# A change to a kernel

A Trainium2 kernel in raw Bass. Each change is traced through the code before it is run; then its result is given, and at the end why.

## The inputs

From the reference program:

~~~python
D_MODEL = 1024
BATCH = 1
SEQ = 1024
DEPTH = 2
DEC_BATCH = 8
DEC_SEQ = 16
PAST_LEN = 128
CHUNK = 64
N_MIXERS = 2
N_A = (DEPTH + 1) // 2
N_B = DEPTH // 2
H_A = 4
DK = D_MODEL // (2 * H_A)
DV = D_MODEL // H_A
QK_W = H_A * DK
V_W = H_A * DV
A_PROJ = 2 * QK_W + 2 * V_W + 2 * H_A
GATE_CAP = 15.0
F_BIAS = 3.0
MLP_CHUNK = 128
G_B = 4
MLP_INNER = 2 * D_MODEL
DG = MLP_INNER // G_B
D_FF = -(-8 * D_MODEL // (3 * 256)) * 256
EPS = 1e-6
kernel_name = 'hybrid_mlstm_chunkmlp_stream_step'
_drawn_inputs = setup_inputs
def setup_inputs(seed: int = 0) -> dict:
    key = jax.random.key(seed)
    ks = jax.random.split(key, 24)
    f32 = jnp.float32
    nrm = lambda k, s, sc: jax.random.normal(k, s, f32) * sc
    a_b_gate = jnp.concatenate([
        nrm(ks[8], (N_A, H_A), 0.1),
        F_BIAS + nrm(ks[9], (N_A, H_A), 0.5)], axis=-1)
    return {
        'x_prompt': nrm(ks[0], (BATCH, SEQ, D_MODEL), 1.0),
        'x_sample': nrm(ks[1], (DEC_BATCH, DEC_SEQ, D_MODEL), 1.0),
        'state_C': nrm(ks[2], (DEC_BATCH, N_A, H_A, DV, DK), 0.1),
        'state_n': nrm(ks[3], (DEC_BATCH, N_A, H_A, DK), 0.5),
        'state_m': nrm(ks[4], (DEC_BATCH, N_A, H_A), 0.5),
        'g_mix': 1.0 + nrm(ks[5], (DEPTH, D_MODEL), 0.02),
        'g_ffn': 1.0 + nrm(ks[6], (DEPTH, D_MODEL), 0.02),
        'g_final': 1.0 + nrm(ks[7], (D_MODEL,), 0.02),
        'a_w_in': nrm(ks[10], (N_A, D_MODEL, A_PROJ), D_MODEL ** -0.5),
        'a_b_gate': a_b_gate,
        'a_g_out': 1.0 + nrm(ks[11], (N_A, V_W), 0.02),
        'a_w_out': nrm(ks[12], (N_A, V_W, D_MODEL), V_W ** -0.5),
        'b_w_in': nrm(ks[13], (N_B, D_MODEL, 2 * MLP_INNER), D_MODEL ** -0.5),
        'b_g_v': 1.0 + nrm(ks[14], (N_B, MLP_INNER), 0.02),
        'b_w_s': nrm(ks[15], (N_B, G_B, MLP_CHUNK, MLP_CHUNK), MLP_CHUNK ** -0.5),
        'b_b_s': 1.0 + nrm(ks[16], (N_B, G_B, MLP_CHUNK), 0.02),
        'b_w_out': nrm(ks[17], (N_B, MLP_INNER, D_MODEL), MLP_INNER ** -0.5),
        'f_w_gu': nrm(ks[18], (DEPTH, D_MODEL, 2 * D_FF), D_MODEL ** -0.5),
        'f_w_down': nrm(ks[19], (DEPTH, D_FF, D_MODEL), D_FF ** -0.5),
    }
def setup_inputs(seed=0):
    import zlib
    import numpy as np
    out = dict(_drawn_inputs(seed))
    spreads = {}
    factors = {'g_ffn': 2.974, 'g_final': 2.865, 'a_g_out': 4.658, 'b_g_v': 2.786, 'b_b_s': 5.418}
    for name, (base, spread) in spreads.items():
        noise = np.random.default_rng([zlib.crc32(name.encode()), seed]).standard_normal(out[name].shape)
        drawn = base * np.exp(spread * noise) if base else spread * noise
        out[name] = __import__('jax').numpy.asarray(drawn.astype(out[name].dtype))
    for name, factor in factors.items():
        out[name] = (out[name] * factor).astype(out[name].dtype)
    return out
~~~

## The kernel

This version passes the check below. Parts that the changes do not touch are left out, as marked.

~~~python
from contextlib import ExitStack
import concourse.bass as bass
import concourse.mybir as mybir
from concourse.alu_op_type import AluOpType as ALU
ACT = mybir.ActivationFunctionType
F32 = mybir.dt.float32
F32R = mybir.dt.float32r
P = 128
D = 1024
KD = D // P
SEQ = 1024
DEC_B, DEC_S = 8, 16
NT = (SEQ + DEC_B * DEC_S) // P
NP = SEQ // P
TOK = NT * P
NG = 3
TG = TOK // NG
TPG = NT // NG
# ... lines 19 to 21 left out
CAP = 15.0
INNER = 2 * D
NF = INNER // P
# ... lines 25 to 30 left out
FREE_UNITS = 5
G_OUT, G_MIX, G_FFN, G_FINAL, G_V, G_ALL = 0, KD, 3 * KD, 5 * KD, 6 * KD, 6 * KD + NF
Q_A, Q_M, Q_WI, Q_EMT, Q_WS, Q_DECAY, NQ = 0, 1, 2, 3, 4, 5, 6
class WeightPhase:
    def __init__(self, before, iterations, slots, back):
        self.base = before.end if before else 0
        self.n, self.slots = len(slots), slots
        self.end = self.base + iterations * self.n
        self.back = back
    def count(self, i, u, add=0):
        return i * self.n + (self.base + u + add)
    def raw(self, u):
        return (self.base + u) % 2
    def loads(self, i, u):
        return i * (self.n // 2) + ((self.base + u) // 2 + 1)
# ... lines 46 to 54 stand in the diff
def block_of(h, q):
    return ((X_B11, X_B12), (X_B21, X_B22))[h][q % 2]
P1, P6, P5, P7, P2, P3, P4 = range(7)
# ... lines 58 to 63 left out
FIRST_GATE = [(0, 0), (1, 0), (0, 1), (1, 1), (0, 2), (0, 3), (1, 2), (1, 3)]
FIRST_UP = [(0, 1), (1, 1), (0, 3), (1, 3), (0, 0), (0, 2), (1, 0), (1, 2)]
LAST_GROUP = [0, 1, 2, 2]
# ... lines 67 to 73 stand in the diff
    return FINALS.index((s, o)) + 1
def step(i, each, add):
    return i * each + (add if type(i) is int else each + add)
def prepared(layer, i, pos):
    return step(i, N_POS, POS_LAYER * layer + pos + 1 - (N_POS - N_POS0 if type(i) is not int or i > 0 else 0))
def product(layer, i, kind, s):
    return step(i, 4, 4 * (N_FFN - 1) * layer - 4 + 2 * kind + s + 1)
def summed_left(layer, i, kind, n):
    return step(i, 8, 8 * (N_FFN - 1) * layer - 8 + 4 * kind + n)
def final_sum(layer, i, kind, s, n):
    return step(i, 12, 12 * (N_FFN - 1) * layer - 12 + 6 * kind + 3 * s + n + 1)
def loaded_raw(layer, i, which):
    return step(i, 48, 16 * (3 * N_FFN * layer + which + 1))
# ... lines 87 to 102 left out
def lo_done(n, g, k):
    return hi_done(n, g, k)
# ... lines 105 to 117 left out
def build(nc, x_prompt, x_sample, state_C, state_n, state_m, g_mix, g_ffn, g_final,
# ... lines 119 to 122 left out
    with ctx:
        def sb(name, shape, dt=F32, stack=ctx):
            return stack.enter_context(nc.sbuf_tensor(name, shape, dt))
        def sem(name):
            return ctx.enter_context(nc.semaphore(name))
        xT = sb("xT", [P, KD, TOK])
        w_raw = [sb(f"w_raw{r}", [P, KD, P]) for r in range(2)]
        w_hi = [sb(f"w_hi{s}", [P, KD, P], F32R) for s in range(3)]
        w_lo = [sb(f"w_lo{s}", [P, KD, P], F32R) for s in range(3)]
        ident = sb("ident", [P, P])
        ones = sb("ones", [P, P])
        gains = sb("gains", [P, G_ALL])
        r_tok = gains[:, 0:NT]
        tri = sb("tri", [P, P])
        tri_s = sb("tri_s", [P, P])
        eps_t = sb("eps_t", [P, 1])
        with ExitStack() as part:
            xn_hi = sb("xn_hi", [P, KD, TOK], F32R, part)
            xn_lo = sb("xn_lo", [P, KD, TOK], F32R, part)
# ... lines 142 to 148 left out
        with ExitStack() as part:
# ... lines 150 to 153 left out
            rstd_f = sb("rstd_f", [P, TOK], F32, part)
# ... lines 155 to 168 left out
        with ExitStack() as part:
            rstd_a = sb("rstd_a", [P, TOK], F32, part)
            hold_q = sb("hold_q", [P, TOK], F32, part)
            ssum_a = sb("ssum_a", [P, TOK], F32, part)
# ... lines 173 to 226 left out
        with ExitStack() as part:
            vs = sb("vs", [P, NT, NF, P], F32, part)
        with ExitStack() as part:
            p_lo = sb("p_lo", [P, NT, NF, P], F32R, part)
# ... lines 231 to 237 stand in the diff
            with ExitStack() as sub:
                w_s_smp = sb("w_s_smp", [P, G_B, P], F32, sub)
            t_b = sb("t_b", [P, 2, TG], F32, part)
            with ExitStack() as sub:
                mix = sb("mix", [P, 2, G_B, P], F32, sub)
            with ExitStack() as sub:
                rstd_b = sb("rstd_b", [P, TOK], F32, sub)
        t_tail = t_b[:, :, :].rearrange("p a t -> p (a t)")[:, G_B * P:2 * TG]
# ... lines 246 to 248 left out
        RQ = INNER // 4
        row_buf = [w_s_in[:, :, :].rearrange("p g s -> p (g s)"), t_b[:, :, :].rearrange("p a t -> p (a t)")[:, 0:RQ]]
        rstd_kept = nc.dram_tensor("rstd_kept", [1, TOK], F32, kind="Internal").ap()
        ps = [ctx.enter_context(nc.psum_tensor(f"ps{b}", [P, 512], F32)) for b in range(8)]
        def bank(b, n=TG):
            return ps[b % 8][:, 0:n]
# ... lines 255 to 261 left out
        raw_loaded = [sem("raw_loaded0"), sem("raw_loaded1")]
        raw_clear = sem("raw_clear")
        hi_split, split, used = sem("hi_split"), sem("units_split"), sem("units_used")
# ... lines 265 to 273 left out
        r_sum, r_root, r_ready = sem("r_sum"), sem("r_root"), sem("r_ready")
        y_sum, y_root, y_done = sem("y_sum"), sem("y_root"), sem("y_done")
        b_rstd_kept, b_rstd_back = sem("b_rstd_kept"), sem("b_rstd_back")
        n_full, n_hi, n_lo = sem("n_full"), sem("n_hi"), sem("n_lo")
# ... lines 278 to 293 left out
        g_silu = [sem(f"g_silu{x}") for x in range(2)]
        h_full = [sem(f"h_full{x}") for x in range(2)]
        h_his = [sem(f"h_his{x}") for x in range(2)]
# ... lines 297 to 304 stand in the diff
        ln_dve, ln_act = sem("ln_dve"), sem("ln_act")
        bv_stat = sem("bv_stat")
        mx_mm, mx_act, mx_dve = sem("mx_mm"), sem("mx_act"), sem("mx_dve")
# ... lines 308 to 311 left out
        bo_half, bo_mm, bo_add = sem("bo_half"), sem("bo_mm"), sem("bo_add")
        yt_pe, yt_act, yt_dve = sem("yt_pe"), sem("yt_act"), sem("yt_dve")
        block = ctx.enter_context(nc.Block())
        def tok(t, g):
# ... lines 316 to 321 stand in the diff
            half = pos % 2
            return t[W_TENSORS[layer][pos % 6 // 2]][:, KH * half:KH * (half + 1), :]
        def raw_half(c, half):
            return w_raw[c][:, KH * half:KH * (half + 1), :]
# ... lines 326 to 332 left out
        def _(sp):
            def load(phase, i, u, src, width=P):
                ahead = phase.count(i, u, -1)
                if type(ahead) is not int or ahead > 0:
                    sp.wait_ge(split, ahead)
                r = phase.raw(u)
                dst = w_raw[r][:, :, 0:width]
                if len(src.shape) == 2:
                    dst = w_raw[r][:, :, :].rearrange("p k n -> p (k n)")
                sp.dma_start(dst, src).then_inc(raw_loaded[r], 16)
# ... lines 343 to 364 left out
            def head(h):
# ... lines 366 to 381 left out
                sp.dma_start(n_nat[:, :], n_in[bass.ds(h, 1)].rearrange("o b d -> (o b) d")).then_inc(n_loaded, 16)
# ... lines 383 to 395 left out
                sp.dma_start(n_to[bass.ds(h, 1)].rearrange("o b d -> (o b) d"), n_nat[:, :]).then_inc(c_stored, 16)
# ... lines 397 to 399 left out
            def ffn(layer, before):
# ... lines 401 to 405 left out
                def load_down(i, c):
                    sp.dma_start(w_raw[c][:, :, :].rearrange("p k n -> p (k n)"),
                                 down[bass.ds(step(i, 2, c), 1)].rearrange("o p n -> (o p) n")).then_inc(f_loaded[c], 16)
                for c in range(2):
                    sp.wait_ge(split, before.end - c)
# ... lines 411 to 417 left out
                with sp.Fori(0, N_FFN - 1) as i:
# ... lines 419 to 427 left out
                    load_down(i, 0)
                    sp.wait_ge(left_lo, prepared(layer, i, 7 + P4))
                    load_down(i, 1)
# ... lines 431 to 439 stand in the diff
                load(W_BU, i, u, b_in[:, :, bass.ds(i * (4 * P) + u * P, P)])
            load_u(0, 0)
# ... lines 442 to 448 stand in the diff
            load_u(0, 2)
            load_u(0, 3)
            sp.wait_ge(mix_ok, 1)
# ... lines 452 to 470 left out
            sp.dma_start(rstd_b[:, :], rstd_kept.to_broadcast([P, TOK])).then_inc(b_rstd_back, 16)
# ... lines 472 to 487 left out
        def _(pool):
# ... lines 489 to 494 left out
            nc.gpsimd.memset(w_raw[0][:, :, :], 0.0).then_inc(raw_clear, 1)
# ... lines 496 to 530 left out
            nc.gpsimd.drain().then_inc(const_ok, 1)
            def split_unit(phase, i, u, slot_free=None):
                r, s = phase.raw(u), phase.slots[u]
                if slot_free is None:
                    pool.wait_ge(used, phase.count(i, u, 1 + FREE_UNITS - phase.back[u]))
                else:
                    pool.wait_ge(*slot_free)
                pool.wait_ge(raw_loaded[r], phase.loads(i, u) * 16)
                nc.gpsimd.tensor_tensor(w_hi[s][:, :, :], w_raw[r][:, :, :],
                                        ones[:, :].unsqueeze(1).to_broadcast([P, KD, P]), ALU.mult)\
                    .then_inc(hi_split, 1)
                pool.wait_ge(hi_split, phase.count(i, u, 1))
                nc.gpsimd.tensor_tensor(w_lo[s][:, :, :], w_raw[r][:, :, :], w_hi[s][:, :, :].bitcast(F32),
                                        ALU.subtract).then_inc(split, 1)
# ... lines 545 to 586 left out
                    for pos in range(4):
                        lower(i, 14 + pos, raw_half(pos % 2, pos // 2))
            ffn(0)
# ... lines 590 to 599 stand in the diff
            with pool.Fori(0, KD // 2) as i:
                for u in range(4):
                    split_unit(W_BO, i, u)
            ffn(1)
        @block.tensor
        def _(pe):
            for _ in range(FREE_UNITS - 1):
                pe.drain().then_inc(used, 1)
            def passes(out, slot, blocks, hi, lo, first, last_one, frees=False, ready=None):
                n, total = 0, 3 * len(blocks)
                for k in blocks:
                    if ready is not None:
                        ready(k)
                    for w, x in ((w_hi, hi), (w_hi, lo), (w_lo, hi)):
                        ins = pe.matmul(out, w[slot][:, k, :], x(k), start=(first and n == 0),
                                        stop=(last_one and n == total - 1))
                        if n == 0 and frees:
                            ins.then_inc(used, 1)
                        n += 1
                return ins
            def unit_piece(phase, u, g, b, norm=None, frees=None):
                def ready(k):
                    pe.wait_ge(n_lo, lo_done(norm, g, k))
                return passes(bank(b), phase.slots[u], range(KD), lambda k: tok(xn_hi[:, k, :], g),
                              lambda k: tok(xn_lo[:, k, :], g), True, True, g == 0 if frees is None else frees,
# ... lines 625 to 638 stand in the diff
            for c in range(NT):
                if c == TPG:
                    pe.wait_ge(rows_loaded, 16 * 5)
                    pe.transpose(ps[6][:, 0:G_ALL], gain_rows[:, :], ident[0:G_ALL, 0:G_ALL])\
                        .then_inc(gains_turned, 1)
                if c % TPG == 0:
                    pe.wait_ge(x_loaded[c // TPG], 16 * TPG)
                if c == TPG:
                    pe.wait_ge(gains_ready, 1)
                for half in range(2):
# ... lines 649 to 651 left out
                    for k in range(4):
                        ins = pe.transpose(ps[t % 8][:, k * P:(k + 1) * P],
                                           x_in[:, c, (4 * half + k) * P:(4 * half + k + 1) * P], ident[:, :])
# ... lines 655 to 657 left out
            pe.wait_ge(split, 1)
            for g in range(NG):
                unit_piece(W_GATES, 0, g, GATE_BANKS[g], 0).then_inc(gt_mm, 1)
# ... lines 661 to 694 left out
            def between(n):
# ... lines 696 to 700 left out
                elif n == 2:
                    pe.wait_ge(r_ready, NG)
# ... lines 703 to 710 left out
            def head(h):
# ... lines 712 to 727 left out
                for u in range(5):
                    pe.wait_ge(split, W_HEADS.count(h, u, 1))
# ... lines 730 to 784 left out
                pe.transpose(ps[t % 8][:, 0:DEC_B], n_nat[:, :], ident[0:DEC_B, 0:DEC_B]).then_inc(t_pe, 1)
# ... lines 786 to 821 left out
                pe.wait_ge(split, W_HEADS.count(h, 5, 1))
                def o_piece(g):
                    t = ticket("o", g)
                    wait_bank(t)
                    unit_piece(W_HEADS, 5, g, t).then_inc(t_pe, 1)
# ... lines 827 to 841 left out
                pe.wait_ge(split, W_HEADS.count(h, 7, 1))
# ... lines 843 to 858 left out
            def ffn(layer, n, bank_free):
# ... lines 860 to 869 left out
                def first_piece(kind, c, q):
                    b = first_bank(c, q)
                    for h in range(2):
                        pos = 4 * kind + 2 * c + h
                        def ready(k):
                            if kind == 0 and c == 0:
                                pe.wait_ge(x_los, 40 * layer + KD * q + KH * h + k + 1)
# ... lines 877 to 879 left out
                def sum_first(g):
                    pe.wait_ge(summed, NG * n + g + 1)
                    pe.matmul(bank(7 - g), ones[:, :], tok(rstd_f[:, :], g), start=True, stop=True).then_inc(r_sum, 1)
                def down(i, first):
                    for g in range(NG):
# ... lines 885 to 888 left out
                        for j in range(KD):
# ... lines 890 to 893 left out
                            if m >= 8:
                                pe.wait_ge(da, step(i, N_DOWN, m + 1))
                            elif first:
                                c, h = C_OF[m % 4]
                                pe.wait_ge(hf, FIRST_UP.index((c, m // 4 * 2 + h)) + 1)
# ... lines 899 to 906 left out
                for at, (c, q) in enumerate(FIRST_GATE):
# ... lines 908 to 915 left out
                    if b > 4:
                        pe.wait_ge(r_root, NG * n + 8 - b)
                    first_piece(0, c, q)
                for c, q in FIRST_UP:
                    pe.wait_ge(gs, FIRST_GATE.index((c, q)) + 1)
# ... lines 921 to 923 left out
                with pe.Fori(0, N_FFN - 1) as i:
                    for kind in range(2):
                        for j, s in STEPS:
# ... lines 927 to 931 left out
                            elif j == P3:
                                pe.wait_ge(p5_added, product(layer, i, kind, s))
                            elif j == P4:
                                pe.wait_ge(p7_added, product(layer, i, kind, s))
                            elif kind == 0:
                                pe.wait_ge(da, step(i, N_DOWN, 4 * s + o + 1))
                            else:
                                pe.wait_ge(gs, step(i, 8, finished(s, o)))
                            combine(bank(4 * s + o, QT), 7 * kind + j, RIGHT[j], s, True, True)\
# ... lines 941 to 986 stand in the diff
                if g == 0:
                    pe.wait_ge(split, W_BU.count(i, u, 1))
# ... lines 989 to 1000 stand in the diff
                    ins = pe.transpose(ps[6 + a][:, g * P:(g + 1) * P], src[:, g, :], ident[:, :])
                ins.then_inc(bw_tr, 1)
            pe.wait_ge(mix_ok, 1)
            for c in range(NT):
                if c in LN_ACT:
                    pe.wait_ge(ln_act, LN_ACT.index(c) + 1)
                else:
                    pe.wait_ge(ln_dve, LN_DVE.index(c) + 1)
                for q in range(4):
# ... lines 1010 to 1012 left out
                    for k in range(FPG):
                        f = FPG * q + k
                        ins = pe.matmul(ps[6 + t % 2][:, k * P:(k + 1) * P], vs[:, c, f, :], mix[:, c // NP, q, :],
# ... lines 1016 to 1026 left out
            with pe.Fori(0, KD // 2) as i:
                for u in range(4):
                    j, a = u // 2, u % 2
                    pe.wait_ge(split, W_BO.count(i, u, 1))
                    for g in range(NG):
                        def ready(k):
                            pe.wait_ge(ps_lo, P_ORDER.index((g, KD * a + k)) + 1)
                        if a == 0:
                            pe.wait_ge(bo_add, i * 6 + 3 * j + g + 1)
                        ins = passes(bank(3 * j + g), W_BO.slots[u], range(KD),
                                     lambda k: tok(p_hi[:, KD * a + k, :], g),
                                     lambda k: p_lo[:, TPG * g:TPG * (g + 1), KD * a + k, :], a == 0, a == 1, g == 0,
                                     ready)
                        ins.then_inc(bo_mm if a else bo_half, 1)
            ffn(1, 3, lambda b: pe.wait_ge(bo_add, 6 + NG * KD - 6 + b + 1))
            pe.wait_ge(d_add[1], N_DOWN * N_FFN + 8)
            for c in range(NT):
                for half in range(2):
# ... lines 1045 to 1051 stand in the diff
                    for k in range(4):
                        ins = pe.transpose(ps[t % 8][:, k * P:(k + 1) * P],
                                           x_gain[:, 4 * half + k, c * P:(c + 1) * P], ident[:, :])
                    ins.then_inc(yt_pe, 1)
        @block.scalar
        def _(act):
            def norm(n, gain, added, dst, squares_free=None, b=7):
                def squares(g):
                    act.activation((sq_late if n else sq_a)[:, g, :, :], tok(xT[:, :, :], g), ACT.Square)\
                        .then_inc(squared, 1)
                for g, k in BY_GROUP:
                    added(g, k)
                    out, says = (xn_hi, n_hi) if n < 4 else (x_gain, n_full)
                    act.activation(tok(out[:, k, :], g), tok(xT[:, k, :], g), ACT.Copy,
                                   scale=gains[:, gain + k:gain + k + 1]).then_inc(says, 1)
                    if squares_free is None and k == KD - 1:
                        squares(g)
                if squares_free is not None:
# ... lines 1070 to 1079 stand in the diff
                    act.activation(tok(dst[:, :], g), bank(b - g % 2), ACT.Sqrt, bias=eps_t[:, :], scale=1.0 / D)\
                        .then_inc(r_root, 1)
            def adds(counter, base):
                return lambda g, k: act.wait_ge(counter, base + KD * g + k + 1)
            def turned(g, k):
                if k == 0:
                    for c in range(g * TPG, (g + 1) * TPG):
# ... lines 1087 to 1093 left out
                    act.wait_ge(xt_dve, TPG * (g + 1))
                    act.wait_ge(xt_act, TPG * (g + 1))
            norm(0, G_MIX, turned, rstd_a, lambda: act.wait_ge(xt_pe, 2 * NT), 4)
            for g in range(NG):
                act.wait_ge(gt_rms, g + 1)
                if g == 0:
                    act.wait_ge(small_loaded, 32)
                    act.activation(g_bias[:, :], g_bias[:, :], ACT.Copy, scale=1.0 / CAP).then_inc(act_step, 1)
                    act.wait_ge(act_step, 1)
                act.activation(tok(gT[0:2 * H, :], g), bank(GATE_BANKS[g])[0:2 * H, :], ACT.Tanh, bias=g_bias[:, :],
                               scale=1.0 / CAP).then_inc(gt_act, 1)
            act.wait_ge(gt_scaled, 2)
            act.activation(small[:, 1, :, :], small[:, 1, :, :], ACT.Exp, scale=-1.0).then_inc(act_step, 1)
            act.wait_ge(act_step, 2)
            act.activation(small[:, 1, :, :], small[:, 1, :, :], ACT.Ln, bias=ones[:, 0:1]).then_inc(gate_act, 1)
# ... lines 1109 to 1111 left out
            act.drain().then_inc(c_stored, 1)
            with act.Fori(0, H) as h:
# ... lines 1114 to 1118 left out
                for g in range(NG):
                    act.wait_ge(a_oscaled, h * 6 + g + 1)
                    act.activation(tok(sig_o[:, 0, :], g), bank(g), ACT.Sigmoid).then_inc(a_sig, 1)
# ... lines 1122 to 1149 left out
                for g in range(NG):
                    t = ticket("o", g)
                    act.wait_ge(a_oscaled, h * 6 + 3 + g + 1)
                    act.activation(tok(sig_o[:, 1, :], g), bank(t), ACT.Sigmoid).then_inc(t_act, 1)
            def ffn(layer, n, gain, added, free):
                def round_left(i, pos, src, *slot_free):
                    act.wait_ge(*slot_free)
                    act.activation(left(layer, w_hi, pos), src, ACT.Copy).then_inc(left_hi, 1)
                def round_first(pos, *slot_free):
                    c, half = (pos // 2 % 2, pos % 2) if pos < 8 else (pos % 2, pos // 2 % 2)
                    act.wait_ge(f_loaded[c], 16 * (3 * N_FFN * layer + pos // 4 + 1))
                    round_left(0, pos, raw_half(c, half), *slot_free)
                def block_hi(q):
                    for k in range(KD):
                        added(LAST_GROUP[q], k)
                        act.activation(xs_hi[:, q // 2, block_of(k // KH, q), k % KH, :], quart(xT[:, k, :], q),
                                       ACT.Copy, scale=gains[:, gain + k:gain + k + 1]).then_inc(x_his, 1)
                def squares(g):
                    act.activation(sq_ffn[g], tok(xT[:, :, :], g), ACT.Square).then_inc(squared, 1)
# ... lines 1169 to 1245 left out
                for g in range(NG):
                    act.wait_ge(r_sum, NG * n + g + 1)
                    act.activation(tok(rstd_f[:, :], g), bank(7 - g), ACT.Sqrt, bias=eps_t[:, :], scale=1.0 / D)\
                        .then_inc(r_root, 1)
# ... lines 1250 to 1256 left out
                for s in range(2):
                    act.wait_ge(x_diff, 2 * layer + s + 1)
                    for k in range(KH):
                        t1 = xs_lo32[:, s, X_T1, k, :]
                        act.activation(t1, t1, ACT.Copy, scale=gains[:, gain + k:gain + k + 1]).then_inc(x_t1, 1)
# ... lines 1262 to 1281 left out
                with act.Fori(1, N_FFN - 2) as i:
                    body(i, False)
                body(N_FFN - 1, True)
# ... lines 1285 to 1295 stand in the diff
            for c in LN_ACT:
                tile = vs[:, c, :, :].rearrange("p f t -> p (f t)")
                act.activation(tile, tile, ACT.Identity, scale=rs_v[:, c, 1:2], bias=rs_v[:, c, 2:3])\
                    .then_inc(ln_act, 1)
            def u_gelu(i, n):
                act.wait_ge(bu_scaled, i * 12 + n + 1)
                act.activation(bank(n % 6), bank(n % 6), ACT.Gelu_apprx_tanh).then_inc(bu_gelu, 1)
# ... lines 1303 to 1316 left out
            with act.Fori(1, NF // 4 - 1) as i:
                for n in range(12):
                    u_gelu(i, n)
            for n in range(12):
                u_gelu(NF // 4 - 1, n)
                for g, f in splits_after(n):
                    if f == 0 or f == KD:
                        piece = 12 * (NF // 4 - 1) + U_PIECES_LAST.index((3, g)) + 1
                        act.wait_ge(bu_mm, piece)
                        act.wait_ge(bu_gate, 6 + piece)
                    act.activation(tiles(tok(p_hi[:, f, :], g)), vs[:, g * TPG:(g + 1) * TPG, f, :], ACT.Copy)\
                        .then_inc(ps_hi, 1)
            def projected(g, k):
# ... lines 1330 to 1340 stand in the diff
                               scale=r_tok[:, c:c + 1]).then_inc(yt_act, 1)
        @block.vector
        def _(dve):
# ... lines 1344 to 1349 left out
            def add_up(n, g):
                sq, ss = {0: (sq_a[:, g, :, :], ssum_a), 2: (sq_late[:, g, :, :], rstd_b),
                          4: (sq_late[:, g, :, :], rstd_f)}.get(n, (sq_ffn[g], rstd_f))
                dve.wait_ge(squared, NG * n + g + 1)
                link(dve.tensor_tensor(sq[:, 0:4, :], sq[:, 0:4, :], sq[:, 4:8, :], ALU.add))
                link(dve.tensor_tensor(sq[:, 0:2, :], sq[:, 0:2, :], sq[:, 2:4, :], ALU.add))
                dve.tensor_tensor(tok(ss[:, :], g), sq[:, 0, :], sq[:, 1, :], ALU.add).then_inc(summed, 1)
            def lower(n, gain, g, k):
                dve.wait_ge(n_hi, hi_done(n, g, k))
                dve.scalar_tensor_tensor(tok(xn_lo[:, k, :], g), tok(xT[:, k, :], g), gains[:, gain + k:gain + k + 1],
                                         tok(xn_hi[:, k, :], g).bitcast(F32), ALU.mult, ALU.subtract).then_inc(n_lo, 1)
            def invert(n, dst):
                for g in range(NG):
                    add_up(n, g)
                for g in range(NG):
                    dve.wait_ge(r_root, NG * n + g + 1)
                    dve.reciprocal(tok(dst[:, :], g), tok(dst[:, :], g)).then_inc(r_ready, 1)
                dve.wait_ge(r_ready, NG * (n + 1))
# ... lines 1368 to 1372 left out
            def turned(g):
# ... lines 1374 to 1381 left out
                dve.wait_ge(xt_dve, TPG * (g + 1))
            for _ in range(6):
                dve.drain().then_inc(wd_add, 1)
                dve.drain().then_inc(bo_add, 1)
            for _ in range(8):
                dve.drain().then_inc(d_add[0], 1)
                dve.drain().then_inc(d_add[1], 1)
            dve.drain().then_inc(a_fac, 1)
# ... lines 1390 to 1396 left out
            for g in range(NG):
                piece = bank(GATE_BANKS[g])[0:2 * H, :]
                dve.wait_ge(gt_mm, g + 1)
                dve.tensor_tensor(piece, piece, tok(rstd_a[0:2 * H, :], g), ALU.mult).then_inc(gt_rms, 1)
# ... lines 1401 to 1455 left out
            def head(h):
# ... lines 1457 to 1478 left out
                def k_evac(g):
                    dve.wait_ge(a_mm, h * 15 + 3 + g + 1)
                    times_rms(tok(kT[:, :], g), 3 + g, g).then_inc(a_evac, 1)
# ... lines 1482 to 1528 left out
                for g in range(NG):
                    t = ticket("wib", g)
                    dve.wait_ge(t_pe, h * NTICK + ticket("wib", NG - 1) + 1)
                    dve.tensor_tensor(tok(qw[:, :], g), tok(qT[:, :], g), bank(t), ALU.mult).then_inc(t_dve, 1)
                dve.wait_ge(t_dve, h * N_DVE + taken(ticket("wib", NG - 1)))
                for g in range(NG):
# ... lines 1535 to 1538 left out
                    dve.tensor_tensor(part, part, tiles(bank(t)), ALU.mult).then_inc(t_dve, 1)
# ... lines 1540 to 1617 left out
            def ffn(layer, n, gain):
# ... lines 1619 to 1628 left out
                for g in range(NG):
                    dve.wait_ge(r_root, NG * n + g + 1)
                    dve.reciprocal(tok(rstd_f[:, :], g), tok(rstd_f[:, :], g)).then_inc(r_ready, 1)
                dve.wait_ge(r_ready, NG * (n + 1))
                def scale_gate(s, o):
                    dve.tensor_tensor(piece_of(hidden32, s, o), bank(4 * s + o, QT),
                                      quart(rstd_f[:, :], 2 * s + C_OF[o][1]), ALU.mult).then_inc(g_scaled[layer], 1)
# ... lines 1636 to 1648 left out
                def add_down(i, m):
                    g, j = m // KD, m % KD
                    dve.wait_ge(d_mm[layer], step(i, N_DOWN, m + 1))
                    dve.tensor_tensor(tok(xT[:, j, :], g), tok(xT[:, j, :], g), bank(m), ALU.add)\
                        .then_inc(d_add[layer], 1)
# ... lines 1654 to 1659 left out
                def gained_minus(s, x, h, n_, minus):
                    for k in range(KH):
                        kk = KH * h + k
# ... lines 1663 to 1674 left out
                for s in range(2):
                    dve.wait_ge(x_t1, 8 * layer + KH * (s + 1))
# ... lines 1677 to 1703 left out
                def body(i):
# ... lines 1705 to 1750 left out
                    for m in range(N_DOWN):
# ... lines 1752 to 1754 left out
                    if before_mixer:
                        lower(2, G_MIX + KD, *BY_GROUP[-1])
                with dve.Fori(0, N_FFN - 2) as i:
# ... lines 1758 to 1789 stand in the diff
            dve.wait_ge(ln_root, 1)
            link(dve.reciprocal(rs_v[:, :, 1], rs_v[:, :, 0]))
            dve.scalar_tensor_tensor(rs_v[:, :, 2], mv[:, :, 0], -1.0, rs_v[:, :, 1], ALU.mult, ALU.mult)\
                .then_inc(ln_scale, 1)
            for c in LN_DVE:
                dve.tensor_scalar(vrow[:, c, :], vrow[:, c, :], mv[:, c, 0:1], rs_v[:, c, 1:2], ALU.subtract, ALU.mult)\
# ... lines 1796 to 1801 left out
            def scale_u(i, n):
                g = u_pieces(i)[0][n][1]
                dve.wait_ge(bu_mm, i * 12 + n + 1)
                dve.tensor_tensor(bank(n % 6), bank(n % 6), tok(rstd_b[:, :], g), ALU.mult).then_inc(bu_scaled, 1)
# ... lines 1806 to 1808 left out
            dve.wait_ge(bu_scaled, 6)
# ... lines 1810 to 1835 left out
            def gate_u(i, n):
# ... lines 1837 to 1856 left out
                dve.tensor_tensor(piece, tiles(buf), tiles(bank(n % 6)), ALU.mult).then_inc(bu_gate, 1)
# ... lines 1858 to 1865 left out
            for n in range(12):
                gate_u(NF // 4 - 1, n)
                for g, f in splits_after(n):
                    dve.wait_ge(ps_hi, P_ORDER.index((g, f)) + 1)
                    dve.tensor_tensor(p_lo[:, g * TPG:(g + 1) * TPG, f, :], vs[:, g * TPG:(g + 1) * TPG, f, :],
                                      tiles(tok(p_hi[:, f, :], g)).bitcast(F32), ALU.subtract).then_inc(ps_lo, 1)
            def project(i, n):
                j, g = n // 3, n % 3
                dve.wait_ge(bo_mm, i * 6 + n + 1)
                out = tok(xT[:, :, :], g)[:, bass.ds(i * 2 + j, 1), :].rearrange("p o t -> p (o t)")
                dve.tensor_tensor(out, out, bank(n), ALU.add).then_inc(bo_add, 1)
            with dve.Fori(0, KD // 2 - 1) as i:
# ... lines 1878 to 1882 left out
                    dve.wait_ge(bo_add, 6 + NG * LAST_K + n - 3 + 1)
                    for k in range(KD):
                        block_lo(1, G_FFN + KD, n - 3, k)
# ... lines 1886 to 1894 stand in the diff
                                  ALU.mult).then_inc(yt_dve, 1)
_INS = ['x_prompt', 'x_sample', 'state_C', 'state_n', 'state_m', 'g_mix', 'g_ffn', 'g_final',
        'a_w_in', 'a_b_gate', 'a_g_out', 'a_w_out', 'b_w_in', 'b_g_v', 'b_w_s', 'b_b_s', 'b_w_out',
        'f_w_gu', 'f_w_down']
_OUTS = [(1, SEQ, D), (DEC_B, DEC_S, D), (1, 1, H, DV, DK), (1, 1, H, DK), (1, 1, H),
         (DEC_B, 1, H, DV, DK), (DEC_B, 1, H, DK), (DEC_B, 1, H), (DEC_B, 1, DEC_S, INNER)]
# ... lines 1901 to 1915 left out
~~~

## The check

Each version is built for the chip and then run in the instruction-level simulator with its race detector on. The run must end, and the outputs must be finite and agree with the reference within bounds. A version can fail by a data race, a semaphore race, a deadlock, NaN or inf, wrong values, a read of memory that it has not written, or a refusal by the build. The simulator fills memory that was never written with NaN and refuses most reads of bytes that still belong to an earlier tile.

## Change 1, to the kernel above

~~~diff
--- before.py
+++ after.py
@@ -46,9 +46,13 @@
 N_FFN = D_FF // (2 * P)
 W_GATES = WeightPhase(None, 1, [0], [5])
 W_HEADS = WeightPhase(W_GATES, H, [2, 1, 0, 2, 0, 2, 1, 0], [3, 3, 3, 3, 2, 2, 5, 3])
-W_BV = WeightPhase(W_HEADS, NF // 4, [2, 1, 0, 1], [3, 2, 3, 2])
-W_BU = WeightPhase(W_BV, NF // 4, [2, 1, 0, 1], [3, 2, 3, 2])
-W_BO = WeightPhase(W_BU, KD // 2, [2, 0, 2, 0], [2] * 4)
+V_GROUPS = NF // 2
+W_BV = WeightPhase(W_HEADS, 1, [2 - u % 3 for u in range(2 * V_GROUPS)], [3] * (2 * V_GROUPS))
+W_BU = WeightPhase(W_BV, NF // 4, [1, 0, 2, 0], [3, 2, 3, 2])
+W_BO = WeightPhase(W_BU, KD // 2, [1, 2, 0, 2], [3, 2, 3, 2])
+V_ROUNDS = [range(0, 5), range(5, NT)]
+V_BANK = [0, 1, 2, 3, 4, 5, 6, 7, 4]
+VW = 2 * P
 KH = KD // 2
 QT = TOK // 4
 X_B11, X_T2, X_T1, X_T3, X_B21, X_B22, X_B12, X_T4, N_X = 0, 1, 2, 3, 4, 5, 6, 6, 7
@@ -67,7 +71,7 @@
 N_DOWN = KD * NG
 N_POS0, N_POS = 12, 18
 POS_LAYER = N_POS0 + N_POS * (N_FFN - 1)
-W_TENSORS = [[2, 1, 0], [1, 2, 0]]
+W_TENSORS = [[2, 1, 0], [1, 0, 2]]
 def first_bank(c, q):
     return 4 * (q // 2) + C_OF.index((c, q % 2))
 def finished(s, o):
@@ -231,7 +235,7 @@
             with ExitStack() as sub:
                 bias_b = sb("bias_b", [P, G_B, P], F32, sub)
             with ExitStack() as sub:
-                stat = sb("stat", [P, NT, NF // 4, 6], F32, sub)
+                stat = sb("stat", [P, NT, V_GROUPS, 6], F32, sub)
             with ExitStack() as sub:
                 w_s_in = sb("w_s_in", [P, G_B, P], F32, sub)
             hold_b = sb("hold_b", [P, G_B * P], F32, part)
@@ -297,8 +301,8 @@
         h_los = [sem(f"h_los{x}") for x in range(2)]
         d_mm = [sem(f"d_mm{x}") for x in range(2)]
         d_add = [sem(f"d_add{x}") for x in range(2)]
-        bv_scaled, bu_scaled = sem("bv_scaled"), sem("bu_scaled")
-        bv_mm, bv_gelu, bv_tr, bv_tok = sem("bv_mm"), sem("bv_gelu"), sem("bv_tr"), sem("bv_tok")
+        bu_scaled = sem("bu_scaled")
+        bv_mm, bv_gelu = sem("bv_mm"), sem("bv_gelu")
         b_loaded, b_mixed = sem("b_loaded"), sem("b_mixed")
         bw_tr, bw_copied, mix_ok = sem("bw_tr"), sem("bw_copied"), sem("mix_ok")
         ln_stat, ln_root, ln_scale = sem("ln_stat"), sem("ln_root"), sem("ln_scale")
@@ -316,6 +320,8 @@
             return t[..., g * TG:(g + 1) * TG]
         def tiles(ap):
             return ap.rearrange("p (c t) -> p c t", c=TPG)
+        def wide(t):
+            return t[:, :, :].rearrange("p (k a) n -> p k (a n)", a=2)
         def quart(t, q):
             return t[..., q * QT:(q + 1) * QT]
         def left(layer, t, pos):
@@ -431,9 +437,11 @@
             ffn(0, W_HEADS)
             sp.wait_ge(left_lo, POS_LAYER)
             b_in = b_w_in[0].rearrange("(k p) n -> p k n", p=P)
-            with sp.Fori(0, NF // 4) as i:
-                for u in range(4):
-                    load(W_BV, i, u, b_in[:, :, bass.ds(i * (4 * P) + (INNER + u * P), P)])
+            for u in range(2 * V_GROUPS):
+                sp.wait_ge(split, W_BV.count(0, u, -1))
+                sp.dma_start(wide(w_raw[W_BV.raw(u)]), b_in[:, KH * (u % 2):KH * (u % 2 + 1),
+                                                            INNER + u // 2 * VW:INNER + (u // 2 + 1) * VW])\
+                    .then_inc(raw_loaded[W_BV.raw(u)], 16)
             sp.wait_ge(r_ready, NG * 3)
             sp.dma_start(rstd_kept, rstd_b[0:1, :]).then_inc(b_rstd_kept, 16)
             def load_u(i, u):
@@ -442,7 +450,7 @@
             load_u(0, 1)
             sp.wait_ge(ln_stat, 1)
             sp.dma_start(w_s_in[:, :, :], b_w_s[0].rearrange("g t s -> t g s")).then_inc(b_loaded, 16)
-            sp.wait_ge(bv_tr, 2 + 12 * (NF // 4))
+            sp.wait_ge(bv_mm, NT * V_GROUPS)
             for b in range(DEC_B):
                 sp.dma_start(w_s_smp[b * DEC_S:(b + 1) * DEC_S, :, 0:DEC_S],
                              b_w_s[0, :, 0:DEC_S, 0:DEC_S].rearrange("g t s -> t g s")).then_inc(b_loaded, 16)
@@ -590,10 +598,8 @@
             split_unit(W_BV, 0, 0, (prod_mm[P4], 4 * (N_FFN - 1)))
             split_unit(W_BV, 0, 1, (d_mm[0], N_DOWN * (N_FFN - 1) + 2 * KD + KH))
             split_unit(W_BV, 0, 2, (d_mm[0], N_DOWN * N_FFN))
-            split_unit(W_BV, 0, 3)
-            with pool.Fori(1, NF // 4) as i:
-                for u in range(4):
-                    split_unit(W_BV, i, u)
+            for u in range(3, 2 * V_GROUPS):
+                split_unit(W_BV, 0, u)
             with pool.Fori(0, NF // 4) as i:
                 for u in range(4):
                     split_unit(W_BU, i, u)
@@ -625,14 +631,14 @@
                               None if norm is None else ready)
             def sum_all(n, g, b=7):
                 pe.wait_ge(summed, NG * n + g + 1)
-                if g == 2:
+                if g == 2 and n == 0:
                     pe.wait_ge(r_root, NG * n + 1)
-                pe.matmul(bank(b - g % 2), ones[:, :], tok((rstd_b if n else ssum_a)[:, :], g), start=True, stop=True)\
-                    .then_inc(r_sum, 1)
+                pe.matmul(bank(b - (g if n else g % 2)), ones[:, :], tok((rstd_b if n else ssum_a)[:, :], g),
+                          start=True, stop=True).then_inc(r_sum, 1)
             def row_sums(n, b=6):
                 for c in range(NT):
                     pe.wait_ge(summed, NG * n + c // TPG + 1)
-                    ins = pe.matmul(bank(b, NT)[:, c:c + 1], rstd_f[:, c * P:(c + 1) * P], ones[:, 0:1],
+                    ins = pe.matmul(bank(b, NT)[:, c:c + 1], (rstd_b if n == 2 else rstd_f)[:, c * P:(c + 1) * P], ones[:, 0:1],
                                     start=True, stop=True)
                 ins.then_inc(y_sum, 1)
             pe.wait_ge(const_ok, 1)
@@ -941,46 +947,45 @@
                                 .then_inc(prod_mm[j], 1)
                     down(i, False)
             ffn(0, 1, lambda b: pe.wait_ge(wd_add, 6 + 24 * H - 6 + b + 1))
-            def v_turn(i, m):
-                pe.wait_ge(bv_gelu, i * 12 + m + 1)
-                if type(i) is not int or m >= 2:
-                    pe.wait_ge(bv_tok, i * 12 + (m - 1))
-                for c in range(TPG):
-                    ins = pe.transpose(bank(6 + m % 2)[:, c * P:(c + 1) * P],
-                                       t_b[:, m % 2, c * P:(c + 1) * P], ident[:, :])
-                ins.then_inc(bv_tr, 1)
-            for _ in range(2):
-                pe.drain().then_inc(bv_tr, 1)
-            for n in range(12):
-                u, g = n // 3, n % 3
-                if g == 0:
-                    pe.wait_ge(split, W_BV.count(0, u, 1))
-                if n < 6:
-                    pe.wait_ge(d_add[0], N_DOWN * N_FFN + n + 1)
-                else:
-                    pe.wait_ge(bv_gelu, n - 6 + 1)
-                unit_piece(W_BV, u, g, n % 6, 2 if u == 0 else None).then_inc(bv_mm, 1)
-                if n == 3:
+            def v_half(group, tiles_, h):
+                u = 2 * group + h
+                pe.wait_ge(split, W_BV.count(0, u, 1))
+                for c in tiles_:
+                    if h == 0:
+                        b = V_BANK[c]
+                        if c == NT - 1:
+                            pe.wait_ge(bv_gelu, NT * group + V_BANK.index(b) + 1)
+                        elif group == 0:
+                            pe.wait_ge(d_add[0], N_DOWN * N_FFN + b + 1)
+                        else:
+                            pe.wait_ge(bv_gelu, NT * (group - 1) + max(t for t in range(NT) if V_BANK[t] == b) + 1)
+                        if group == 1 and c >= 5:
+                            pe.wait_ge(r_root, NG * 2 + 8 - b)
+                        if group == 0 and b == 7:
+                            pe.wait_ge(y_root, 1)
+                    for k in range(KH):
+                        kk = KH * h + k
+                        if group == 0:
+                            pe.wait_ge(n_lo, lo_done(2, c // TPG, kk))
+                        for m, (x, w) in enumerate(((xn_hi, w_hi), (xn_lo, w_hi), (xn_hi, w_lo))):
+                            ins = pe.matmul(bank(V_BANK[c], VW), x[:, kk, c * P:(c + 1) * P],
+                                            wide(w[W_BV.slots[u]])[:, k, :], start=(kk == 0 and m == 0),
+                                            stop=(kk == KD - 1 and m == 2))
+                            if c == tiles_[0] and k == 0 and m == 0 and tiles_ is V_ROUNDS[h]:
+                                ins.then_inc(used, 1)
+                    if h == 1:
+                        ins.then_inc(bv_mm, 1)
+            for group in range(V_GROUPS):
+                v_half(group, V_ROUNDS[0], 0)
+                if group == 1:
+                    for g in range(NG):
+                        sum_all(2, g)
+                v_half(group, V_ROUNDS[0], 1)
+                if group == 0:
                     pe.wait_ge(d_add[0], N_DOWN * N_FFN + 8)
-                    sum_all(2, 0)
-                    sum_all(2, 1)
-                if n == 4:
-                    sum_all(2, 2)
-                for m in range(min(2 * (n - 5), n - 1), min(2 * (n - 4), n)):
-                    if n >= 5:
-                        pe.wait_ge(r_root, NG * 3)
-                        v_turn(0, m)
-            with pe.Fori(1, NF // 4) as i:
-                for u in range(4):
-                    pe.wait_ge(split, W_BV.count(i, u, 1))
-                    for g in range(NG):
-                        n = 3 * u + g
-                        pe.wait_ge(bv_gelu, i * 12 + (n - 5))
-                        unit_piece(W_BV, u, g, n % 6).then_inc(bv_mm, 1)
-                        if n == 0:
-                            v_turn(i - 1, 11)
-                        else:
-                            v_turn(i, n - 1)
+                    row_sums(2, 7)
+                v_half(group, V_ROUNDS[1], 0)
+                v_half(group, V_ROUNDS[1], 1)
             def u_piece(i, n):
                 order, frees = u_pieces(i)
                 u, g = order[n]
@@ -989,12 +994,10 @@
                 pe.wait_ge(bu_gate, i * 12 + (n + 1))
                 unit_piece(W_BU, u, g, n % 6, None, n in frees).then_inc(bu_mm, 1)
             for n in range(6):
-                pe.wait_ge(bv_gelu, 12 * (NF // 4) - 6 + n + 1)
+                pe.wait_ge(bv_gelu, NT * (V_GROUPS - 1) + max(t for t in range(NT) if V_BANK[t] == n) + 1)
                 u_piece(0, n)
-                if n == 0:
-                    v_turn(NF // 4 - 1, 11)
             pe.wait_ge(b_loaded, 16 * (1 + DEC_B))
-            pe.wait_ge(bv_tok, 12 * (NF // 4))
+            pe.wait_ge(bv_gelu, NT * V_GROUPS)
             pe.wait_ge(bw_copied, 1)
             for a, src in enumerate((w_s_in, w_s_smp)):
                 for g in range(G_B):
@@ -1045,7 +1048,7 @@
                     t = 2 * c + half
                     if t == 6:
                         row_sums(4)
-                        pe.wait_ge(y_done, 1)
+                        pe.wait_ge(y_done, 2)
                     if t >= 8:
                         pe.wait_ge(yt_act if half else yt_dve, (t - 8) // 2 + 1)
                     pe.wait_ge(n_full, KD * (c // TPG + 1))
@@ -1070,10 +1073,10 @@
                     squares_free()
                     for g in range(NG):
                         squares(g)
-                if n == 4:
-                    act.wait_ge(y_sum, 1)
-                    act.activation(r_tok[:, :], bank(6, NT), ACT.Sqrt, bias=eps_t[:, :], scale=1.0 / D)\
-                        .then_inc(y_root, 1)
+                if n > 0:
+                    act.wait_ge(y_sum, n // 2)
+                    act.activation(r_tok[:, :], bank(7 if n == 2 else 6, NT), ACT.Sqrt, bias=eps_t[:, :],
+                                   scale=1.0 / D).then_inc(y_root, 1)
                     return
                 for g in range(NG):
                     act.wait_ge(r_sum, NG * n + g + 1)
@@ -1285,11 +1288,22 @@
             ffn(0, 1, G_FFN, adds(wd_add, 6 + 24 * (H - 1)),
                 [(used, W_HEADS.end + 3), (used, W_HEADS.end + 4), (wd_mm, 24 * H)])
             norm(2, G_MIX + KD, adds(d_add[0], 8 + 24 * (N_FFN - 1)), rstd_b)
-            with act.Fori(0, NF // 4) as i:
-                for n in range(12):
-                    act.wait_ge(bv_scaled, i * 12 + n + 1)
-                    act.wait_ge(bv_tr, i * 12 + n + 1)
-                    act.activation(t_b[:, n % 2, :], bank(n % 6), ACT.Gelu_apprx_tanh).then_inc(bv_gelu, 1)
+            act.wait_ge(y_done, 1)
+            def gelu_v(group, at, n):
+                act.wait_ge(bv_mm, at * NT + (n + 1) if type(at) is not int else NT * at + n + 1)
+                act.activation(vs[:, n, bass.ds(group * 2, 2), :].rearrange("p f t -> p (f t)"), bank(V_BANK[n], VW),
+                               ACT.Gelu_apprx_tanh, scale=r_tok[:, n:n + 1]).then_inc(bv_gelu, 1)
+            for n in range(NT):
+                gelu_v(0, 0, n)
+            for g in range(NG):
+                act.wait_ge(r_sum, NG * 2 + g + 1)
+                act.activation(tok(rstd_b[:, :], g), bank(7 - g), ACT.Sqrt, bias=eps_t[:, :], scale=1.0 / D)\
+                    .then_inc(r_root, 1)
+            for n in range(NT):
+                gelu_v(1, 1, n)
+            with act.Fori(2, V_GROUPS) as i:
+                for n in range(NT):
+                    gelu_v(i, i, n)
             act.wait_ge(ln_stat, 1)
             act.activation(rs_v[:, :, 0], mv[:, :, 1], ACT.Sqrt, bias=eps_t[:, :]).then_inc(ln_root, 1)
             act.wait_ge(ln_scale, 1)
@@ -1330,11 +1344,11 @@
                 act.wait_ge(bo_half, NG * KD)
                 act.wait_ge(bo_add, 6 + NG * LAST_K + g + 1)
             ffn(1, 3, G_FFN + KD, projected,
-                [(used, W_BU.end + FREE_UNITS), (used, W_BO.end + FREE_UNITS - 1), (bo_mm, NG * KD)])
+                [(used, W_BO.end - 3 + FREE_UNITS), (used, W_BO.end + FREE_UNITS - 1), (bo_mm, NG * KD)])
             def finished_group(g, k):
                 act.wait_ge(d_add[1], 8 + 24 * (N_FFN - 1) + KD * g + (k + 1 if k < 6 else KD))
             norm(4, G_FINAL, finished_group, None)
-            act.wait_ge(y_done, 1)
+            act.wait_ge(y_done, 2)
             for c in range(NT):
                 act.wait_ge(yt_pe, 2 * c + 2)
                 act.activation(y_out[:, c, D // 2:D], ps[(2 * c + 1) % 8][:, :], ACT.Copy,
@@ -1758,32 +1772,23 @@
                     body(i)
                 body(N_FFN - 1)
             ffn(0, 1, G_FFN)
-            invert(2, rstd_b)
+            for g in range(NG):
+                add_up(2, g)
+            dve.wait_ge(y_root, 1)
+            dve.reciprocal(r_tok[:, :], r_tok[:, :]).then_inc(y_done, 1)
+            for g in range(NG):
+                dve.wait_ge(r_root, NG * 2 + g + 1)
+                dve.reciprocal(tok(rstd_b[:, :], g), tok(rstd_b[:, :], g)).then_inc(r_ready, 1)
+            dve.wait_ge(r_ready, NG * 3)
             for _ in range(6):
                 dve.drain().then_inc(bu_gate, 1)
             vrow = vs[:, :, :, :].rearrange("p c f t -> p c (f t)")
-            with dve.Fori(0, NF // 4) as i:
-                def scale_v(n):
-                    dve.wait_ge(bv_mm, i * 12 + n + 1)
-                    dve.tensor_tensor(bank(n % 6), bank(n % 6), tok(rstd_b[:, :], n % 3), ALU.mult)\
-                        .then_inc(bv_scaled, 1)
-                scale_v(0)
-                for n in range(12):
-                    u, g = n // 3, n % 3
-                    if n < 11:
-                        scale_v(n + 1)
-                    dve.wait_ge(bv_tr, i * 12 + n + 3)
-                    chunk = vs[:, g * TPG:(g + 1) * TPG, bass.ds(i * 4 + u, 1), :]
-                    dve.tensor_copy(chunk.rearrange("p c o t -> p c (o t)"), tiles(bank(6 + n % 2)))\
-                        .then_inc(bv_tok, 1)
-                    if u == 3:
-                        dve.wait_ge(bv_tok, i * 12 + n + 1)
-                        for c in range(g * TPG, (g + 1) * TPG):
-                            ins = dve.bn_stats(stat[:, c, bass.ds(i, 1), :].rearrange("p o s -> p (o s)"),
-                                               vrow[:, c, bass.ds(i * (4 * P), 4 * P)])
-                        ins.then_inc(bv_stat, 1)
-            dve.wait_ge(bv_stat, NG * (NF // 4))
-            dve.wait_ge(bv_gelu, 12 * (NF // 4))
+            with dve.Fori(0, V_GROUPS) as i:
+                for c in range(NT):
+                    dve.wait_ge(bv_gelu, i * NT + (c + 1))
+                    dve.bn_stats(stat[:, c, bass.ds(i, 1), :].rearrange("p o s -> p (o s)"),
+                                 vrow[:, c, bass.ds(i * VW, VW)]).then_inc(bv_stat, 1)
+            dve.wait_ge(bv_stat, NT * V_GROUPS)
             for c in range(NT):
                 ins = dve.bn_aggr(mv[:, c, :], stat[:, c, :, :].rearrange("p q s -> p (q s)"))
             ins.then_inc(ln_stat, 1)
@@ -1886,9 +1891,9 @@
             ffn(1, 3, G_FFN + KD)
             for g in range(NG):
                 add_up(4, g)
-            dve.wait_ge(y_root, 1)
+            dve.wait_ge(y_root, 2)
             dve.reciprocal(r_tok[:, :], r_tok[:, :]).then_inc(y_done, 1)
-            dve.wait_ge(y_done, 1)
+            dve.wait_ge(y_done, 2)
             for c in range(NT):
                 dve.wait_ge(yt_pe, 2 * c + 1)
                 dve.tensor_scalar(y_out[:, c, 0:D // 2], ps[(2 * c) % 8][:, :], r_tok[:, c:c + 1], None,
~~~

### Trace

1. Diff, in order:
- Phase tables: `W_BV` becomes 16 units on slots 2,1,0,... with back 3. `W_BU` and `W_BO` get new slots. `V_ROUNDS`, `V_BANK` and `VW` are new.
- `W_TENSORS[1]` becomes `[1, 0, 2]`.
- `stat` becomes [P, 9, 8, 6].
- `bv_scaled`, `bv_tr` and `bv_tok` go.
- `wide` views a unit as [P, 4, 256].
- SP: V loads in half-K blocks; a `bv_mm` wait replaces the `bv_tr` one.
- Pool: units 3..15 in a Python loop.
- PE: `sum_all` on banks 7,6,5; `row_sums(2, 7)`; `v_half` replaces pieces and transposes; U waits on `bv_gelu`.
- ACT: `norm(2)` roots into `r_tok`; `gelu_v` writes `vs`; three later roots of `rstd_b`.
- DVE: reciprocal of `r_tok`, then of `rstd_b`; `bn_stats` per tile.
- `y_root` and `y_done` thresholds become 2 in the tail.

2. Sizes. NT = 9, NF = 16, V_GROUPS = 8. Bases: W_HEADS ends at 33, W_BV at 49, W_BU at 65, W_BO at 81. The old ends are equal, so raw parity is unchanged. Unit 0 of W_BV has index 33, raw 1, and `loads` = 17; the odd indices 1..33 are 17 loads. Unit 1: index 34, raw 0, `loads` = 18. Both agree.

3. Does a V split overwrite a slot in use? `used` starts at 4, so unit j adds the value j+5. `split_unit` waits for K+6-3 = K+3, the increment of unit K-2. In `v_half`, h=0 signals in round 0 and h=1 in round 1, by `tiles_ is V_ROUNDS[h]`. The h=1 signal comes after round 1 of h=0, so unit 2g has been read by then. The TensorE page says matmuls complete in program order, so K-3 is finished at that count. Unit 3 (index 36) waits for 39, the increment of unit 34. No overwrite.

4. Phase boundaries. The last BV slots are index 46 on slot 1, 47 on slot 0 and 48 on slot 2. BU u0 (49, slot 1) back 3 matches 46. BU u1 (50, slot 0) back 2 is stricter than needed. u2 (51, slot 2) back 3 matches 48, and u3 (52, slot 0) back 2 matches 50. BO u0 (65, slot 1) has last user 61; u1 (66, slot 2) has 63 with back 2; u2 (67, slot 0) has 64 with back 3; u3 (68, slot 2) has 66 with back 2. The order inside `u_pieces` is left out. For layer 1, slot 1 was last read by 77 and waits for used 83, the increment of 78. Slot 0 was last read by 79 and waits for 85, the increment of 80. Slot 2 waits for `bo_mm` 24. These fit.

5. Operands. `wide(w_raw)` is [P,4,256]; the source slice has 4 K blocks and 256 columns, and its last column end is INNER + 8*256 = 4096. The matmul takes a stationary 128x128 of `xn_hi` or `xn_lo` and a moving 256 columns, and writes 256 fp32, half a bank. Legal shapes. `stat` grows 864 bytes per partition; the total cannot be formed from the printed lines.

6. `r_tok` is `gains[:, 0:9]`, covering the G_OUT columns and the first G_MIX column. Their printed readers (norm 0 at column 8) come before. The later gains used start at G_MIX + KD = 16, so `norm(2)` does not destroy a live gain.

7. Group 0, PE. Tiles 0..4 take banks 0..4 after `d_add[0] >= 24*N_FFN + b + 1`, the last add of each bank. `row_sums(2, 7)` follows a wait for `d_add` +8, which frees bank 7. ACT roots it and signals `y_root` 1, DVE inverts it and signals `y_done` 1, and ACT starts `gelu_v(0, 0, 0)`. Tile 7 reuses bank 7 only after `pe.wait_ge(y_root, 1)`. Tile 8 reuses bank 4 after `bv_gelu >= 5`. Group 0 finishes with bv_mm = 9 and bv_gelu = 9.

8. Group 1, round 0. Tile 4 waits for `bv_gelu >= 9*0 + 8 + 1` = 9, so all of group 0 has been evacuated. Can `sum_all(2, g)` overwrite banks 7,6,5 while a gelu reads them? That same wait closes it. Sums go out, round 0 h=1 takes bv_mm to 14, and ACT roots three groups. `r_root` stood at 6 (n=0 gives 3, n=1 gives 3), so it reaches 9.

9. Group 1, round 1, h=0, `V_ROUNDS[1]` = 5,6,7,8. The line `if group == 1 and c >= 5:` then `pe.wait_ge(r_root, NG * 2 + 8 - b)`:
- c=5, b=5: r_root >= 9.
- c=6, b=6: r_root >= 8.
- c=7, b=7: r_root >= 7.
- c=8, b=`V_BANK[8]`=4: r_root >= 6+8-4 = 10.
The guard tests c, not b, so tile 8 enters it with bank 4.

10. Can `r_root` reach 10 here? The printed increments are three in `norm(0)`, three per `ffn`, and three after the group 0 gelus. DVE's `r_root, NG * n + g + 1` waits with n = 2 expect 7..9 at this point, which agrees with a count of 9. The tenth increment is in ACT's `ffn(1, 3, ...)`. ACT must first pass `gelu_v(1, 1, 5)`, which waits for `bv_mm >= 15`. PE increments `bv_mm` only in the h=1 pass, after tile 8 of h=0, so it remains at 14. PE waits for ACT and ACT waits for PE. DVE also stops, in its `bn_stats` loop at bv_gelu >= 15. No other engine increments `r_root` in a printed line.

11. Remaining places. The DVE order in `add_up(2)`, `y_root`, `r_root`, `r_ready` is reachable: ACT's roots need r_sum, which PE gives without anything later from DVE. SP's `r_ready >= 9` is met. The tail `y_done` 2 and `y_root` 2 match two increments each. `bn_stats` waits for each tile's gelu at i*9+c+1, matching the ACT order.

12. Weighing. The slot, bank and `r_tok` changes close. The wait for `r_root` 10 at group 1, tile 8 lies on the straight path of PE and is unmet on every schedule; no printed line before it gives a race. The forecast is a deadlock in the second column group of the V projection, with PE at `r_root >= 10` and ACT at `bv_mm >= 15`.

Verdict before the run: it deadlocks (chance of passing: 3 in 100).

### Result

The version deadlocked.

~~~text
DeadlockException: Deadlock detected!
simulate(): machine quiescent with 44 timeline(s) still parked — deadlock:
  core 0 I-10358: parked on SemWait { wait: SyncWait { sync_type: semaphore, id: 207, ant_name: Some("bv_mm"), wait_mode: sem_ge_imm, wait_value: Some(15), wait_reg: None }, receive_overhead_ns: 8 }
  core 0 I-14888: parked on SemWait { wait: SyncWait { sync_type: semaphore, id: 208, ant_name: Some("bv_gelu"), wait_mode: sem_ge_reg, wait_value: None, wait_reg: Some("DVE_tmp_13232") }, receive_overhead_ns: 11 }
  core 0 I-299: parked on SemWait { wait: SyncWait { sync_type: semaphore, id: 117, ant_name: Some("units_split"), wait_mode: sem_ge_imm, wait_value: Some(39), wait_reg: None }, receive_overhead_ns: 0 }
  core 0 I-5072: parked on SemWait { wait: SyncWait { sync_type: semaphore, id: 145, ant_name: Some("r_root"), wait_mode: sem_ge_imm, wait_value: Some(10), wait_reg: None }, receive_overhead_ns: 29 }
[cut]
~~~

## Trying a fix

Steps 9 and 10 found this: PE's `r_root` wait for 10 at tile 8 of group 1, whose guard tests `c` although `V_BANK[8]` is 4. The message's `bv_mm` 15 is ACT's `gelu_v(1, 1, 5)`; `units_split` 39 is SP loading V unit 7.

~~~diff
--- before.py
+++ after.py
@@ -960,5 +960,5 @@
                         else:
                             pe.wait_ge(bv_gelu, NT * (group - 1) + max(t for t in range(NT) if V_BANK[t] == b) + 1)
-                        if group == 1 and c >= 5:
+                        if group == 1 and b >= 5:
                             pe.wait_ge(r_root, NG * 2 + 8 - b)
                         if group == 0 and b == 7:
~~~

Banks 5, 6 and 7 hold the sums and keep their waits for 9, 8 and 7; bank 4 holds none and keeps its `bv_gelu` wait for 14. PE then reaches the h=1 pass and raises `bv_mm` to 15. The risk is a fault that the deadlock hid: the w_s_smp load no longer follows the transposes, and the order in `u_pieces` is left out. The printed counts close, so a pass is more likely than not. Chance of passing: 77 in 100.

The patched version passed the check.

The run confirms the cause and shows that no further fault was hidden in what the check covers; the patched version was not run on a chip. The patch cures the fault and gives up nothing of the change: banks 5, 6 and 7 keep their `r_root` waits, and bank 4, which holds no sum, loses only a wait that no increment reachable before it could meet. The forecast's worry over the order in `u_pieces` rested on left-out lines.

## Why change 1 failed

The code decides the case: a `wait_ge` never ends when its value is above every count reachable before it. Before the change no such guard was needed. The V pieces used banks `n % 6`, the sums used banks 7 and 6, and the transposes that shared those two banks came after a wait for `r_root` at `NG * 3`. The Trainium skill's page on debugging hangs lists unsatisfiable semaphore waits as a cause of hangs, so a chip would hang too.

The trace in hindsight. Steps 9 and 10 decided it, and both hold: step 9 evaluated the guard for each of tiles 5 to 8, and step 10 counted the increments and closed the cycle between PE and ACT. Step 4 left the order inside `u_pieces` unresolved because its lines are not printed, and step 5 could not form the space total. The patched version, which differs in one line, built and passed, so neither gave a fault under the check. The pass also bears out the bank and `r_tok` checks of steps 6 to 8.

To carry over. When tiles are mapped to PSUM banks through a table with a reused bank, evaluate each guarded wait for every tile, the reused one included. Compare the largest value asked for with the increments that can occur before that point.
